# A change to a kernel

A Trainium2 kernel in raw Bass. Each change is traced through the code before it is run; then its result is given, and at the end why.

## The inputs

From the reference program:

~~~python
D_MODEL = 1024
BATCH = 1
SEQ = 512
DEPTH = 1
HEAD_DIM = 64
N_ATT_HEADS = 12
ATT_WIDTH = N_ATT_HEADS * HEAD_DIM
DILATED_PATTERNS = ((128, 1), (512, 4), (2048, 16))
ATT_BLOCK = 128
SSM_EXPAND = 2
SSM_INNER = SSM_EXPAND * D_MODEL
SSM_HEAD_DIM = 64
SSM_HEADS = SSM_INNER // SSM_HEAD_DIM
SSM_GROUPS = 8
SSM_STATE = 128
SSM_CONV = 4
SSM_CHUNK = 128
CONV_DIM = SSM_INNER + 2 * SSM_GROUPS * SSM_STATE
FFN_HIDDEN = 4 * D_MODEL
N_BRANCHES = 2
IN_SPLITS = (ATT_WIDTH, ATT_WIDTH, ATT_WIDTH, SSM_INNER, CONV_DIM, SSM_HEADS, N_BRANCHES * D_MODEL)
IN_PROJ_WIDTH = sum(IN_SPLITS)
RMS_EPS = 1e-6
D_MIX = D_MODEL
D_CONV = D_MIX // 2
D_RET = D_MIX - D_CONV
N_RET_HEADS = 4
RET_HEAD_DIM = D_RET // N_RET_HEADS
CONV_WIDTH = 31
CHUNK = 128
D_FF = ((8 * D_MODEL // 3 + 255) // 256) * 256
D_PLE = 256
ROPE_BASE = 10000.0
EPS = 1e-6
D_IN = 2 * D_CONV + 4 * D_RET
_drawn_inputs = setup_inputs
def setup_inputs(seed=0):
    out = dict(first_inputs(seed))
    for name, value in second_inputs(seed + 1).items():
        if name != "x":
            out[name + "_2"] = value
    return out
def setup_inputs(seed=0):
    import zlib
    import numpy as np
    out = dict(_drawn_inputs(seed))
    spreads = {}
    factors = {'b_gate': 8.0,
     'mix_pre_norm_2': 6.559,
     'conv_dw_b_2': 22.25,
     'conv_ln_w_2': 46.185,
     'conv_ln_b_2': 46.036,
     'mix_post_norm_2': 33.197,
     'ffn_pre_norm_2': 41.984,
     'ffn_post_norm_2': 174.815,
     'ple_post_norm_2': 200.0}
    for name, (base, spread) in spreads.items():
        noise = np.random.default_rng([zlib.crc32(name.encode()), seed]).standard_normal(out[name].shape)
        drawn = base * np.exp(spread * noise) if base else spread * noise
        out[name] = __import__('jax').numpy.asarray(drawn.astype(out[name].dtype))
    for name, factor in factors.items():
        out[name] = (out[name] * factor).astype(out[name].dtype)
    return out
~~~

## The kernel

This version passes the check below. Parts that the changes do not touch are left out, as marked.

~~~python
from collections import namedtuple
import numpy as np
import concourse.bass as bass
from concourse import mybir
F32 = mybir.dt.float32
F32R = mybir.dt.float32r
ALU = mybir.AluOpType
ACT = mybir.ActivationFunctionType
P = 128
T = 512
D = 1024
C8 = D // P
# ... lines 13 to 20 left out
HPG = S_HEADS // GROUPS
# ... lines 22 to 50 left out
MIX2_ORDER += [(part, h) for h in range(R_HEADS) for part in ("q2", "k2", "v2", "g2")]
# ... lines 52 to 59 left out
CONV_TAPS = [(0, t) for t in range(1, 11)]
CONV_TAPS += [tap for t in range(1, 21) for tap in ((0, t + 10), (1, t))]
CONV_TAPS += [(1, t) for t in range(21, 25)]
CONV_TAPS += [tap for t in range(1, 7) for tap in ((1, t + 24), (2, t))]
CONV_TAPS += [(2, t) for t in range(7, 13)]
CONV_TAPS += [tap for t in range(1, 19) for tap in ((2, t + 12), (3, t))]
CONV_TAPS += [(3, t) for t in range(19, CONV31)]
ROW = {("ret", 0): 0, ("ret", 1): 1, ("ret", 2): 2, "ln": 3, ("ret", 3): 4}
ROW_AT = {n: (8, 12, 48) if n == ROW["ln"] else (0, 4, 40) for n in ROW.values()}
R_BANK, R_OFF = (4, 5, 7, 5), (0, 0, 0, 3 * P)
LAST_TAP = [CONV_TAPS.index((c, CONV31 - 1)) for c in range(D_CONV // P)]
# ... lines 71 to 96 left out
for _name, _n in (("pre1", 8), ("post1", 8), ("fpre1", 8), ("fpost1", 8), ("gate_b", 16), ("ssm_norm", 16),
                  ("d_skip", 16), ("conv4", GROUPS * 4 * (CONV4 + 1)),
                  ("pre2", 8), ("post2", 8), ("fpre2", 8), ("fpost2", 8), ("ple", 8),
                  ("conv31", 4 * (CONV31 + 1)), ("ln_w", 4), ("ln_b", 4),
# ... lines 101 to 140 left out
def block_program(nc, weights, x, p, vectors, constants, att_tables, ret_tables, acs_dram, out):
    base = (nc.sbuf_base + 63) // 64 * 64
    top = [base]
    def place(name, shape, dt=F32, at=None):
        size = 4 * int(np.prod(shape[1:]))
        offset = top[0] if at is None else at
        if at is None:
            top[0] += (size + 31) // 32 * 32
        return nc.alloc_sbuf_tensor_at(name, shape, dt, offset=offset)
# ... lines 150 to 161 left out
    half = place("half", [P, 32])
# ... lines 163 to 165 left out
    tiny = place("tiny", [P, 64])
# ... lines 167 to 172 left out
    work = top[0] + (u_at - top[0]) % 2048
    K = 1024
    y = place("y", [P, 2 * GROUPS, T], at=work)
    y_lo = place("y_lo", [P, 2 * GROUPS, T], F32R, at=work)
    dist = place("dist", [P, 2 * T], at=work)
    bias = place("bias", [P, 2, T], at=work + 4 * K)
    att_hi = place("att_hi", [P, PAIRS, T], F32R, at=work + 8 * K)
    att_lo = place("att_lo", [P, PAIRS, T], F32R, at=work + 20 * K)
    x_hi = place("x_hi", [P, C8, T], F32R, at=work + 8 * K)
    x_lo = [place(f"x_lo{n}", [P, C8 // 2, T], F32R, at=work + (24, 64)[n] * K) for n in range(2)]
    x_factor = place("x_factor", [P, T], at=s_at)
    m_at = work + 32 * K
    att_acc = place("att_acc", [P, C8, T], at=m_at)
    mix_hi = place("mix_hi", [P, C8, T], F32R, at=m_at)
    logits = place("logits", [P, 4, T], at=m_at)
    p_t = place("p_t", [P, 4, QB, P], at=m_at + 8 * K)
    g_at = work + 48 * K
    post = place("post", [P, 8, T], at=g_at)
    hd = place("hd", [P, 8, P], at=g_at + 8 * K)
    acs_h = place("acs_h", [S_HEADS, T], at=g_at + 12 * K)
    zz = place("zz", [P, 4, T], at=g_at + 16 * K)
    y_hi = place("y_hi", [P, 2 * GROUPS, T], F32R, at=g_at)
    xd = place("xd", [P, QB, 2 * P], at=g_at + 24 * K)
    xw = place("xw", [P, QB, 2 * P], at=g_at + 28 * K)
    k_t = [place(f"k_t{n}", [P, T], at=g_at + (24 + 2 * n) * K) for n in range(2)]
    q_t = [place(f"q_t{n}", [P, T], at=g_at + (28 + 2 * n) * K) for n in range(2)]
    tail = g_at + 32 * K
    b_tok = place("b_tok", [P, QB, P], at=tail)
    v_tok = place("v_tok", [P, QB, P], at=tail)
    states = place("states", [P, 3, 2 * P], at=tail + 2 * K)
    v_t = place("v_t", [P, T], at=tail + 2 * K)
    gm = place("gm", [P, QB, P], at=tail + 5 * K)
    mix_lo = [place("mix_lo0", [P, C8 // 2, T], F32R, at=tail), place("mix_lo1", [P, C8 // 2, T], F32R, at=s_at)]
    bc = place("bc", [P, HPG, T], at=xs_at)
    decay = place("decay", [P, HPG, T], at=xs_at + 8 * K)
    th = place("th", [P, 2, T], at=s_at)
    y_g = place("y_g", [P, 2, T], at=s_at + 4 * K)
    v_at = work + 40 * K
    v_hi = place("v_hi", [P, C8, T], F32R, at=v_at)
    v_lo = place("v_lo", [P, C8, T], F32R, at=v_at + 16 * K)
    t_at = work + 72 * K
    tmp = place("tmp", [P, 2, T], at=t_at)
    p_raw = place("p_raw", [P, 2, T], at=t_at + 12 * K)
    wide = place("wide", [P, C8, T], at=v_at + 16 * K)
    ffn_acc = place("ffn_acc", [P, C8, T], at=work)
    glu = place("glu", [P, 8, T], at=v_at)
    cat31 = place("cat31", [P, 4, T + CONV31 - 1], at=work)
    cv = place("cv", [P, 4, T], at=work + 8704)
    rt = place("rt", [P, 6, T], at=work + 17 * K)
    r_at = work + 29 * K
    r_q = place("r_q", [P, T], at=r_at)
    r_k = place("r_k", [P, T], at=r_at + 2 * K)
# ... lines 225 to 230 stand in the diff
    r_vtok = place("r_vtok", [P, QB, P], at=t_at + 8 * K)
    r_s = place("r_s", [P, QB * (QB + 1) // 2 * P], at=t_at + 10 * K)
    r_o = place("r_o", [P, T], at=t_at + 15 * K)
    x_scale = place("x_scale", [P, T], at=t_at + 17 * K)
    S_OFF = [0, 512, 896, 1152]
    early = {}
    for _name, _first, _places in (("ffn", UNIT0["ffn"], (16, 24, 48)), ("mix2", UNIT0["mix2"], (30, 72, 80)),
                                   ("swiglu", UNIT0["swiglu"], (16, 24, 32))):
        for _j, _k in enumerate(_places):
            early[_first + _j] = (place(f"{_name}_hi{_j}", [P, TILES * P], F32R, at=work + _k * K)[:],
                                  place(f"{_name}_lo{_j}", [P, TILES * P], F32R, at=work + (_k + 4) * K)[:])
        for _u, _slot in ((_first + 3, _first % RING), (_first + 4, (_first + 3) % RING)):
            early[_u] = (w_hi[:, _slot, :], w_lo[:, _slot, :])
    def halves(u, slot):
        if isinstance(u, int) and u in early:
            return early[u]
        return w_hi[:, slot, :], w_lo[:, slot, :]
    h_hi = place("h_hi", [P, H2, T], F32R, at=work)
    h_lo = place("h_lo", [P, H2, T], F32R, at=work + 44 * K)
    gate = place("gate", [P, 3, T], at=work + 16 * K)
    gate_t = place("gate_t", [P, 3, T], at=work + 22 * K)
    h_tmp = place("h_tmp", [P, T], at=work + 88 * K)
    h_scale = place("h_scale", [P, T], at=cst_at + 4 * 3 * P)
    pj = place("pj", [P, C8, T], at=work)
    ple_tanh = place("ple_tanh", [P, 2, T], at=t_at)
    ps = [nc.alloc_psum_tensor(f"bank{i}", [P, T], F32) for i in range(8)]
    ms, rb = ps[2], ps[3]
    rb_half = (ps[3][:, 0:H], ps[6][:, H:T])
    rb_last = (ps[3][:, 0:H], ps[4][:, H:T])
    two_tail = [ps[b][:].rearrange("p (a n) -> p a n", a=2) for b in (4, 6)]
    one_tail = [ps[b][:, 0:H] for b in (5, 7)]
    sems = {}
    def sem(name):
        if name not in sems:
            sems[name] = nc.alloc_semaphore(name)
        return sems[name]
    landed = [sem(f"slot_landed{s}") for s in range(RING)]
    x_landed = [sem(f"x_landed{c}") for c in range(C8 // 2)]
    hi_done, lo_done, slot_inside = sem("hi_done"), sem("lo_done"), sem("slot_ended_inside_output")
    out_ready = [sem("out_ready0"), sem("out_ready1"), None, sem("out_ready3"), None, None, None, sem("out_ready7")]
    out_free = [sem("out_free0"), sem("out_free1"), None, sem("out_free3"), None, None, None, sem("out_free7")]
    sq_ready, sq_used = sem("sq_ready"), sem("sq_used")
    var_ready, sd_ready = sem("var_ready"), sem("sd_ready")
    factor_ready, rb_ready = sem("factor_ready"), sem("rb_ready")
    n_ready, u_hi_ready, u_ready = sem("n_ready"), sem("u_hi_ready"), sem("u_ready")
    x_ready = sem("x_ready")
    def v(name, k=0, n=1):
        return vec[:, VEC[name] + k:VEC[name] + k + n]
    def chunk(a, c):
        return a(c) if callable(a) else a[:, c, :]
# ... lines 281 to 298 left out
    with block:
# ... lines 300 to 334 left out
        def _(pool):
# ... lines 336 to 381 left out
            for u in range(mix0, glu1):
                low_halves(u)
                for h in range(R_HEADS):
# ... lines 385 to 390 left out
                    if h < R_HEADS - 2 and u == JOBS["g2", h + 1].unit + RING:
# ... lines 392 to 403 left out
        def _(pe):
# ... lines 405 to 767 left out
            def unit2(name, between={}, apart=0, bank=None):
                job = JOBS[name]
                pe.wait_ge(lo_done, job.unit + 1)
                pe.wait_ge(out_free[job.bank], job.m + 1 - apart)
                for t in range(TILES):
                    if t in between:
                        between[t]()
                    last = exact(ps[job.bank if bank is None else bank][:], job.unit % RING, t, u_hi[:, t, :], u_lo[:, t, :],
                                 t == 0, t == TILES - 1, job.unit)
                last.then_inc(out_ready[job.bank], 1)
# ... lines 778 to 804 left out
            def spread(bank, factor):
                pe.wait_ge(sem("row_factor"), factor + 1)
# ... lines 807 to 810 left out
            def ret_spread(h):
                spread(6, ROW["ret", h]).then_inc(sem("ret_rb"), 1)
            def conv_mean(c0, c1):
                for c in range(c0, c1):
                    pe.wait_ge(sem("conv_done"), max(c + 1, 3))
                    last = mm(ps[2][:], ones, cv[:, c, :], start=(c == 0), stop=(c == 3))
                if c1 == 4:
                    last.then_inc(sem("mean_sum"), 1)
            def conv_squares(c0, c1):
                pe.wait_ge(sem("centred"), 4)
                for c in range(c0, c1):
                    pe.wait_ge(sem("centred_squared"), c + 1)
                    for t in range(QB):
                        last = mm(ps[2][:, t:t + 1], ln_t[:, c, t * P:(t + 1) * P], ones[:, 0:1],
                                  start=(c == 0 and t == 0), stop=(c == 3), skip_group_check=True)
                if c1 == 4:
                    last.then_inc(sem("ln_summed"), 1)
            def out2_chunk(n):
                c = OUT2_CHUNKS[n]
                if c >= 4:
                    pe.wait_ge(sem("ret_split"), c - 3)
                else:
                    pe.wait_ge(sem("conv_split"), c + 1)
                for j in range(3):
                    job = JOBS["out2", j]
                    if n == 0:
                        pe.wait_ge(lo_done, job.unit + 1)
                        if job.bank < 2:
                            pe.wait_ge(out_free[job.bank], job.m + 1)
                        else:
                            pe.wait_ge(sem("conv_done"), 4)
                    last = exact(ps[job.bank][:], job.unit % RING, c, v_hi[:, c, :], v_lo[:, c, :], n == 0, n == C8 - 1)
                    if n == C8 - 1:
                        last.then_inc(out_ready[job.bank], 1)
            four_units(Turn("mix2"), 24, "fpost1")
            unit2(("a", 2), {2: lambda: wide_sum("pre2"), 6: lambda: stat_broadcast(STATS["pre2"][1])}, 2, SIXTH)
            unit2(("b", 2), {}, 2, FIFTH)
            unit2(("a", 3))
            unit2(("b", 3))
            last_head = R_HEADS - 1
            for h in range(R_HEADS):
                unit2(("q2", h), {2: lambda: ret_spread(h - 2)} if h > 1 else {})
                if h:
                    ret_scores(h - 1)
                    values_turn(h - 1)
                unit2(("k2", h))
                if h:
                    ret_values(h - 1)
                unit2(("v2", h))
                if h:
# ... lines 861 to 867 stand in the diff
            conv_squares(0, 2)
            out2_chunk(0)
            conv_squares(2, 4)
            ret_values(last_head)
# ... lines 872 to 881 stand in the diff
                if job.bank < 2:
                    pe.wait_ge(out_free[job.bank], job.m + 1)
                for t in range(TILES):
                    last = exact(ps[job.bank][:], job.unit % RING, t, v_hi[:, t, :], v_lo[:, t, :], t == 0, t == TILES - 1)
                last.then_inc(out_ready[job.bank], 1)
            halved_tail("post2", JOBS["out2", 0].unit, v_hi, v_lo)
            four_units(Turn("swiglu"), 40, "post2")
            apart_unit(Turn("swiglu", 1), 0, FIFTH, {2: lambda: wide_sum("fpre2"),
                                                     6: lambda: stat_broadcast(STATS["fpre2"][1])})
            apart_unit(Turn("swiglu", 1), 1, SIXTH)
            for j in range(2, 4):
                unit(Turn("swiglu", 1), j, j % 2, j // 2, u_hi, u_lo)
            with pe.Fori(2, H2 // 2) as i:
                turn = Turn("swiglu", i)
                for j in range(4):
                    unit(turn, j, j % 2, j // 2, u_hi, u_lo)
            q, k = STATS["fpost2"]
            for i in range(2):
                turn = Turn("down2", i)
                for n in range(4):
                    for s in range(3):
                        chunks = range(s * TILES, min(H2, (s + 1) * TILES))
                        unit(turn, 3 * n + s, n % 2, n // 2, h_hi, h_lo,
                             sem("hidden2_ready") if (i, n) == (0, 0) else None, 0,
                             [(t, c) for t, c in enumerate(chunks)], first=(s == 0), last=(s == 2))
            turn = Turn("ple_proj")
            pe.wait_ge(sem("p_split"), 1)
            for n in range(C8):
                if n == 1:
                    stat_sum(q + C8)
                elif n == 3:
                    stat_broadcast(k)
                bank = n % 2
                if n % 4 == 0:
                    pe.wait_ge(lo_done, turn.unit(n // 4) + 1)
                pe.wait_ge(out_free[bank], turn.out(bank, n // 2) + 1)
                for c in range(2):
                    last = exact(ps[bank][:], turn.slot(n // 4), n % 4 * 2 + c, s_hi[:, c, :], s_lo[:, c, :],
                                 c == 0, c == 1)
                last.then_inc(out_ready[bank], 1)
            keep_clock(3, bank=7, cols=3 * P)
            outputs("ple_gate", WHOLE, u_hi, u_lo, u_ready, 56)
            halved_tail("ple", Turn("ple_gate").unit(0), u_hi, u_lo)
            freed(pe, Turn("ple_gate", 1), 0, 0)
            keep_clock(2, bank=0, cols=3 * P)
            half_sum("ple", 1)
            keep_clock(2, bank=0, cols=3 * P)
            half_spread("ple", 1)
        @block.scalar
        def _(act):
# ... lines 932 to 962 left out
            def load_root_table():
                af(tiny[:, 62:63], tiny[:, 63:64], ACT.Sqrt)
# ... lines 965 to 1003 left out
            def raw_high(c):
                act.wait_ge(x_landed[c // 2], 16 if c >= 2 else 32)
                af(x_hi[:, c, :], xs[:, c, :], ACT.Identity, scale=pre1_w[:, c:c + 1]).then_inc(sem("x_hi_done"), 1)
# ... lines 1007 to 1014 left out
            load_root_table()
# ... lines 1016 to 1047 left out
            def q_in(i):
                evict(("q", i), q_t[i % 2][:], scale=-float(HEAD) ** -0.5)
# ... lines 1050 to 1055 left out
            def exponentials(step):
                n = (step % QB + 1) * P
                for h in range(2):
                    block, b = 2 * (step % 2) + h, (2 * step + h) % 8
                    act.wait_ge(sem("logits_done"), 2 * step + h + 1)
                    af(logits[:, block, 0:n], logits[:, block, 0:n], ACT.Exp, scale=-1.0,
                       bias=tiny[:, 8 + b:9 + b], accum_out=tiny[:, 16 + b:17 + b]).then_inc(sem("exp_done"), 1)
# ... lines 1063 to 1071 left out
            def first_tap(g, j):
# ... lines 1073 to 1081 left out
                af(post[:, 4 * (g % 2) + j, :], ps[job.bank][:], ACT.Identity, scale=vec[:, at + CONV4 - 1:at + CONV4],
                   bias=vec[:, at + CONV4:at + CONV4 + 1]).then_inc(sem("first_tap"), 1)
                refill(group_jobs(g)[j])
            def tanh_conv(g, j):
# ... lines 1086 to 1088 left out
                af(th[:, j % 2, :], post[:, 4 * (g % 2) + j, :], ACT.Tanh, scale=0.5).then_inc(sem("tanh_done"), 1)
            def z_tanh(g, j):
# ... lines 1091 to 1094 left out
                af(zz[:, 2 * (g % 2) + j, :], ps[job.bank][:], ACT.Tanh, scale=0.5).then_inc(sem("z_tanh"), 1)
# ... lines 1096 to 1102 left out
            def decays(g, a):
# ... lines 1104 to 1107 left out
                for h in heads:
                    for c in range(QB):
                        w = slice(c * P, (c + 1) * P)
                        last = af(decay[:, h, w], bc[:, h, w], ACT.Relu, scale=-1.0,
                                  bias=heads_t[:, 1, c, g * HPG + h:g * HPG + h + 1])
                    last.then_inc(sem("decay_gap"), 1)
                for h in heads:
                    act.wait_ge(sem("decay_gap"), g * 4 + h + 1)
                    af(decay[:, h, :], decay[:, h, :], ACT.Exp, scale=-1.0).then_inc(sem("decay_exp"), 1)
# ... lines 1117 to 1132 left out
            for step in range(QB * PAIRS):
# ... lines 1134 to 1155 left out
                if step == 2:
                    act.wait_ge(sem("dt_abs"), 1)
                    af(hd[:, 4, :], hd[:, 3, :], ACT.Exp, scale=-1.0).then_inc(sem("dt_exp"), 1)
# ... lines 1159 to 1227 left out
            def gate_a(c):
# ... lines 1229 to 1234 left out
                af(th[:, c % 2, :], ps[job.bank][:], ACT.Tanh, scale=0.5, bias=half[:, c:c + 1])\
                    .then_inc(out_free[job.bank], 1)
                refill(("ga", c))
            def gate_s(c):
# ... lines 1239 to 1242 left out
                af(sq[:, c % 2, :], ps[job.bank][:], ACT.Tanh, scale=0.5, bias=half[:, C8 + c:C8 + c + 1])\
# ... lines 1244 to 1285 left out
            load_root_table()
# ... lines 1287 to 1293 left out
            def high(name, first_x, h, c):
                act.wait_ge(x_ready, first_x + h * C8 + c + 1)
                af(u_hi[:, c, HALF[h]], xs[:, c, HALF[h]], ACT.Identity, scale=v(name, c)).then_inc(u_hi_ready, 1)
# ... lines 1297 to 1352 left out
            def glu_value(n):
                job = JOBS["a", n]
                act.wait_ge(out_ready[job.bank], job.m + 1)
                af(glu[:, 2 * n, :], ps[{1: THIRD, 2: SIXTH}.get(n, job.bank)][:], ACT.Copy, scale=0.5)\
# ... lines 1357 to 1384 left out
            load_root_table()
# ... lines 1386 to 1407 left out
            def glu_tanh(n):
                act.wait_ge(out_free[JOBS["b", n].bank], JOBS["b", n].m + 2)
                af(glu[:, 2 * n + 1, :], glu[:, 2 * n + 1, :], ACT.Tanh, scale=0.5).then_inc(sem("glu_tanh"), 1)
            def conv_seed(c):
# ... lines 1412 to 1414 left out
                af(ps[2 + c % 2][:], cat31[:, c, 0:T], ACT.Identity, scale=conv_weight(c, 0)).then_inc(sem("conv_seeded"), 1)
            def conv_out(c):
                act.wait_ge(sem("tap_done"), LAST_TAP[c] + 1)
                af(cv[:, c, :], ps[2 + c % 2][:], ACT.Identity, bias=conv_weight(c, CONV31)).then_inc(sem("conv_done"), 1)
# ... lines 1419 to 1432 left out
            def gate_tanh(h):
                job = JOBS["g2", h]
# ... lines 1435 to 1437 left out
                af(r_o[:], r_g[:, h % 2, :], ACT.Tanh, scale=0.5).then_inc(sem("r_g_tanh"), 1)
# ... lines 1439 to 1448 left out
            def row_root(n):
                act.wait_ge(sem("row_var"), n + 1)
                var, sd, _ = ROW_AT[n]
                af(tiny[:, sd:sd + QB], tiny[:, var:var + QB], ACT.Sqrt).then_inc(sem("row_sd"), 1)
            def ret_high(h):
                act.wait_ge(sem("ret_normed"), h + 1)
                af(v_hi[:, h + 4, :], r_o[:], ACT.Copy).then_inc(sem("ret_hi"), 1)
            glu_tanh(0)
            act.wait_ge(out_ready[JOBS["a", 2].bank], JOBS["a", 2].m + 1)
            refill(("b", 1))
            conv_seed(0)
            glu_value(2)
            refill(("a", 2))
            glu_tanh(1)
            conv_seed(1)
            refill(("b", 2))
            glu_value(3)
            refill(("a", 3))
            glu_tanh(2)
            refill(("b", 3))
            glu_tanh(3)
            for h in range(R_HEADS):
                head_in("q2", h, r_q)
                if h:
                    values_by_token(h - 1)
                head_in("k2", h, r_k)
                swapped(h)
                if h == 1:
                    conv_out(0)
                    conv_seed(2)
                if h:
                    ret_square(h - 1)
                if h == 3:
                    conv_out(2)
                head_in("v2", h, r_v)
                if h == 3:
                    load_root_table()
                if h:
                    row_root(ROW["ret", h - 1])
                if h < 3:
                    refill(("g2", h))
                if h:
                    ret_high(h - 1)
                if h == 1:
                    conv_out(1)
                    conv_seed(3)
                if h < 3:
                    gate_tanh(h)
            last_head = R_HEADS - 1
            conv_out(3)
            refill(("g2", last_head))
            for c in range(4):
                act.wait_ge(sem("centred"), c + 1)
                af(ln_t[:, c, :], cv[:, c, :], ACT.Square).then_inc(sem("centred_squared"), 1)
            values_by_token(last_head)
# ... lines 1504 to 1528 stand in the diff
                act.wait_ge(out_ready[job.bank], job.m + 1)
                if c < 4:
                    refill(("out2", c))
                square(q + c, c, ps[job.bank][:])
                af(y_u[:, c, :], ps[job.bank][:], ACT.Copy).then_inc(out_free[job.bank], 1)
                if c == 3:
                    for early_unit in range(3):
                        early_split("swiglu", early_unit)
            early_split("swiglu", 3)
            load_root_table()
            two_ready("post2", 0)
            square_two("post2", 0, two_tail[0])
            copy_two("post2", 0)
            one_ready("post2", 0)
            square_one("post2", 0, one_tail[0])
            copy_one("post2", 0)
            half_root("post2", 0)
            high_and_tail("post2", "fpre2", 32)
            second_high("post2", "fpre2", 32, "swiglu", beside=True)
            early_split("swiglu", 5)
            early_split("swiglu", 6)
            stat_root(STATS["fpre2"][1])
            af(tiny[:, 62:63], tiny[:, 63:64], ACT.Tanh)
            def gated_high(i):
                turn = Turn("swiglu", i)
                for n in range(2):
                    ahead(turn, 2 * n)
                    freed(act, turn, 0, n)
                    af(sq[:, 1, :], sq[:, 0, :], ACT.Tanh, scale=0.5).then_inc(sem("gate2_tanh"), 1)
                    ahead(turn, 2 * n + 1)
                    act.wait_ge(sem("hidden2_made"), i * 2 + n + 1)
                    af(h_hi[:, i * 2 + n, :], h_tmp[:], ACT.Copy).then_inc(sem("hidden2_hi"), 1)
            def opening_tanh(n):
                if n:
                    act.wait_ge(sem("opening_scaled"), n)
                else:
                    freed(act, Turn("swiglu", 0), 0, 0)
                af(gate_t[:, n, :], gate[:, n, :], ACT.Tanh, scale=0.5).then_inc(sem("gate2_tanh"), 1)
            def opening_high(n):
                act.wait_ge(sem("hidden2_made"), n + 1)
                af(h_hi[:, n, :], h_tmp[:], ACT.Copy).then_inc(sem("hidden2_hi"), 1)
            ended(act, Turn("swiglu", 1), 0)
            early_split("swiglu", 7)
            for n in range(3):
                opening_tanh(n)
            early_split("swiglu", 8)
            opening_high(0)
            ahead(Turn("swiglu", 1), 2)
            opening_high(1)
# ... lines 1578 to 1580 left out
            af(sq[:, 1, :], sq[:, 0, :], ACT.Tanh, scale=0.5).then_inc(sem("gate2_tanh"), 1)
# ... lines 1582 to 1613 left out
            for c in range(WHOLE):
# ... lines 1615 to 1619 left out
                af(ple_tanh[:, c % 2, :], ps[j % 2][:], ACT.Tanh, scale=0.5).then_inc(out_free[j % 2], 1)
# ... lines 1621 to 1625 left out
            def tanh_two(h):
                two_ready("ple", h)
                af(ple_tanh[:, 1, :].rearrange("p (a n) -> p a n", a=2), two_tail[h], ACT.Tanh, scale=0.5)\
                    .then_inc(sem("tail_tanh"), 1)
            def tanh_one(h):
                one_ready("ple", h)
                af(ple_tanh[:, 0, 0:H], one_tail[h], ACT.Tanh, scale=0.5).then_inc(sem("tail_tanh"), 1)
# ... lines 1633 to 1650 left out
        def _(dve):
            tt, ts, stt = nc.vector.tensor_tensor, nc.vector.tensor_scalar, nc.vector.scalar_tensor_tensor
# ... lines 1653 to 1663 left out
            def factors(width, eps, k, input_var=None):
                if input_var is None:
                    ts(tiny[:, 0:4], ms[:, 0:QB], 1.0 / width, eps, ALU.mult, ALU.add).then_inc(var_ready, 1)
                else:
                    ts(tiny[:, 0:4], ms[:, 0:QB], 1.0 / width, None, ALU.mult)
# ... lines 1669 to 1708 left out
            def factored(name, dst, scale=None):
# ... lines 1710 to 1713 left out
                if scale is None:
                    tt(dst, src, rows, ALU.mult).then_inc(out_free[job.bank], 1)
                else:
                    stt(out=dst, in0=src, scalar=scale, in1=rows, op0=ALU.mult, op1=ALU.mult)\
                        .then_inc(out_free[job.bank], 1)
            def half_var(name, h, eps, input_var):
                at, col = slice(2 * h, 2 * h + 2), slice(52 + 2 * h, 54 + 2 * h)
                dve.wait_ge(sq_used, STATS[name][0] + WHOLE + 2 * h + 2)
                if input_var is None:
                    ts(tiny[:, at], ms[:, at], 1.0 / D, eps, ALU.mult, ALU.add).then_inc(var_ready, 1)
                else:
                    ts(tiny[:, at], ms[:, at], 1.0 / D, None, ALU.mult)
# ... lines 1726 to 1747 left out
            def halved_norm(name, y, scale, n0, eps=EPS, input_var=None, evict=None):
# ... lines 1749 to 1783 left out
                def rest(i):
                    h, c = divmod(i, C8)
                    dve.wait_ge(u_hi_ready, n0 + i + 1)
                    stt(out=u_lo[:, c, HALF[h]], in0=xs[:, c, HALF[h]], scalar=v(scale, c),
# ... lines 1788 to 1807 left out
            nc.vector.memset(half[:], 0.0).then_inc(out_free[1], 1)
# ... lines 1809 to 1825 left out
            ts(half[:, 0:16], v("gate_b", 0, 16), 0.5, None, ALU.mult)
            ts(half[:, 16:32], v("d_skip", 0, 16), 0.5, None, ALU.mult)
# ... lines 1828 to 1835 left out
            def biases(i):
                for h in range(2):
                    stt(out=bias[:, h, :], in0=dist[:, 0:T], scalar=slopes[:, 2 * i + h:2 * i + h + 1],
                        in1=dist[:, T:2 * T], op0=ALU.mult, op1=ALU.add)
                dve.drain()
            def logit(step):
                n = (step % QB + 1) * P
                for h in range(2):
# ... lines 1844 to 1848 left out
                    nc.vector.tensor_tensor_reduce(
                        out=logits[:, block, 0:n], in0=ps[2 + block][:, 0:n], in1=bias[:, h, T - n:T],
                        scale=1.0, scalar=3e38, op0=ALU.add, op1=ALU.min,
                        accum_out=tiny[:, 8 + b:9 + b]).then_inc(sem("logits_done"), 1)
            def normal(step):
                n = (step % QB + 1) * P
                for h in range(2):
# ... lines 1856 to 1859 left out
                    ts(logits[:, block, 0:n], logits[:, block, 0:n], tiny[:, 44 + b:45 + b], None, ALU.mult)\
# ... lines 1861 to 1873 left out
            def dt_parts():
                dve.drain()
                ts(hd[:, 1, :], hd[:, 0, :], 0.0, None, ALU.min)
                ts(hd[:, 2, :], hd[:, 0, :], 0.0, None, ALU.max)
                dve.drain()
                tt(hd[:, 3, :], hd[:, 2, :], hd[:, 1, :], ALU.subtract).then_inc(sem("dt_abs"), 1)
            def dt_ratio():
                dve.wait_ge(sem("dt_exp"), 2)
                ts(hd[:, 1, :], hd[:, 4, :], 2.0, None, ALU.add)
# ... lines 1883 to 1889 left out
                ts(hd[:, 0, :], hd[:, 5, :], 1.0 / 17, None, ALU.mult)
# ... lines 1891 to 1894 left out
            def dt_done():
# ... lines 1896 to 1902 left out
                ts(heads_t[:, 0, :, :], heads(3), 0.125, None, ALU.mult)
# ... lines 1904 to 2045 left out
            def y_gate(g, j):
                dve.wait_ge(sem("y_done"), 2 * g + j + 1)
                skip = half[:, 16 + 2 * g + j:17 + 2 * g + j]
# ... lines 2049 to 2055 left out
            def y_factors(g):
# ... lines 2057 to 2060 left out
                ts(tiny[:, 0:4], tiny[:, 4:8], 1.0 / (2 * P), 4 * EPS, ALU.mult, ALU.add).then_inc(sem("ssm_var"), 1)
# ... lines 2062 to 2068 left out
                ts(tiny[:, 52:56], tiny[:, 52:56], -0.5, 1.5, ALU.mult, ALU.add)
# ... lines 2070 to 2192 left out
            ts(tiny[:, 56:60], ms[:, 0:QB], 1.0 / D, EPS, ALU.mult, ALU.add)
# ... lines 2194 to 2220 left out
            def tables_scaled():
# ... lines 2222 to 2224 left out
                ts(half[:, 0:4], v("ln_b", 0, 4), 0.5, None, ALU.mult)
# ... lines 2226 to 2237 left out
            def taps(first, end):
                for n in range(first, end):
                    c, t = CONV_TAPS[n]
                    if t == 1:
                        dve.wait_ge(sem("conv_seeded"), c + 1)
                    else:
                        dve.wait_ge(sem("tap_done"), CONV_TAPS.index((c, t - 1)) + 1)
                    at = VEC["conv31"] + c * (CONV31 + 1) + t
                    stt(out=ps[2 + c % 2][:], in0=cat31[:, c, t:t + T], scalar=vec[:, at:at + 1], in1=ps[2 + c % 2][:],
                        op0=ALU.mult, op1=ALU.add).then_inc(sem("tap_done"), 1)
# ... lines 2248 to 2254 left out
                dve.wait_ge(sem("sine_part"), 2 * R_HEADS)
                for j, dst in enumerate((rot_q, rot_k)):
                    dve.wait_ge(sem("cosine_part"), 2 * (R_HEADS - 1) + j + 1)
                    tt(dst[:], dst[:], rot_s[:, j, :], ALU.add).then_inc(sem("rotated"), 1)
            def decayed(h):
                for kb, made in ((0, 1), (1, 3), (3, 3), (2, 4)):
                    n = T - kb * P
                    dve.wait_ge(sem("r_scores"), h * 4 + made)
                    stt(out=r_s[:, S_OFF[kb]:S_OFF[kb] + n], in0=ps[R_BANK[kb]][:, R_OFF[kb]:R_OFF[kb] + n],
                        scalar=tiny[:, 56 + kb:57 + kb], in1=rt[:, h + 2, 0:n], op0=ALU.mult, op1=ALU.mult)\
                        .then_inc(sem("decayed"), 1)
            def ret_gate(h):
                job = JOBS["g2", h]
                dve.wait_ge(out_ready[job.bank], job.m + 1)
                tt(r_g[:, h % 2, :], ps[job.bank][:], x_scale[:], ALU.mult).then_inc(out_free[job.bank], 1)
            def ret_silu(h):
                dve.wait_ge(sem("r_g_tanh"), h + 1)
                stt(out=r_g[:, h % 2, :], in0=r_o[:], scalar=1.0, in1=r_g[:, h % 2, :], op0=ALU.add, op1=ALU.mult)
            def row(n, k):
                at = ROW_AT[n][k]
                return tiny[:, at:at + QB]
            def row_var(n, sums, width):
                ts(row(n, 0), sums, 1.0 / width, EPS, ALU.mult, ALU.add).then_inc(sem("row_var"), 1)
            def row_factor(n):
                dve.wait_ge(sem("row_sd"), n + 1)
                nc.vector.reciprocal(row(n, 2), row(n, 1))
                dve.drain()
                stt(out=tiny[:, 52:56], in0=row(n, 2), scalar=-0.5, in1=row(n, 2), op0=ALU.mult, op1=ALU.mult)
                dve.drain()
                tt(tiny[:, 52:56], tiny[:, 52:56], row(n, 0), ALU.mult)
                dve.drain()
                stt(out=row(n, 2), in0=tiny[:, 52:56], scalar=1.5, in1=row(n, 2), op0=ALU.add, op1=ALU.mult)\
                    .then_inc(sem("row_factor"), 1)
            def ret_var(h):
                dve.wait_ge(sem("ret_summed"), h + 1)
                row_var(ROW["ret", h], ps[6][:, 0:QB], P)
            def ret_norm(h):
                dve.wait_ge(sem("ret_rb"), h + 1)
                stt(out=r_g[:, h % 2, :], in0=r_g[:, h % 2, :], scalar=0.5, in1=ps[6][:], op0=ALU.mult, op1=ALU.mult)
                dve.drain()
                tt(r_o[:], r_g[:, h % 2, :], ps[7][:], ALU.mult).then_inc(sem("ret_normed"), 1)
            def ret_rest(h):
                dve.wait_ge(sem("ret_hi"), h + 1)
                tt(v_lo[:, h + 4, :], r_o[:], v_hi[:, h + 4, :].bitcast(F32), ALU.subtract).then_inc(sem("ret_split"), 1)
            def centre(c):
                dve.wait_ge(sem("mean_sum"), 1)
                stt(out=cv[:, c, :], in0=ps[2][:], scalar=-1.0 / D_CONV, in1=cv[:, c, :], op0=ALU.mult, op1=ALU.add)\
                    .then_inc(sem("centred"), 1)
            def ln_scale(c):
# ... lines 2304 to 2312 stand in the diff
                tt(v_lo[:, c, :], cv[:, c, :], v_hi[:, c, :].bitcast(F32), ALU.subtract).then_inc(sem("conv_split"), 1)
            glu_scale(0)
            glu_product(0)
            taps(0, 2)
            glu_scale(1)
            taps(2, 4)
            glu_product(1)
            taps(4, 6)
            glu_scale(2)
            taps(6, 14)
            tables_scaled()
            glu_scale(3)
            taps(14, 16)
            glu_product(2)
            taps(16, 18)
            glu_product(3)
            taps(18, 32)
            rotate(0)
            taps(32, 36)
            ret_gate(0)
            taps(36, 44)
            ret_silu(0)
            decayed(0)
            done = 63
            taps(44, done)
            for h in range(2):
                ret_var(h)
                rotate(h + 1)
                row_factor(ROW["ret", h])
                taps(done, done + 1)
                ret_gate(h + 1)
                ret_norm(h)
                taps(done + 1, done + 7)
                decayed(h + 1)
                ret_silu(h + 1)
                taps(done + 7, done + 27 if h == 0 else 115)
                done += 27
# ... lines 2350 to 2358 stand in the diff
                centre(c)
            ret_gate(3)
            decayed(3)
            ret_silu(3)
            dve.wait_ge(sem("ln_summed"), 1)
# ... lines 2364 to 2384 stand in the diff
                dve.wait_ge(sem("gate2_tanh"), k + 1)
                stt(out=sq[:, 1, :], in0=sq[:, 1, :], scalar=1.0, in1=sq[:, 0, :], op0=ALU.add, op1=ALU.mult)
                dve.drain()
            def hidden(k):
                dve.drain()
                stt(out=h_tmp[:], in0=sq[:, 1, :], scalar=0.5, in1=h_scale[:], op0=ALU.mult, op1=ALU.mult)\
                    .then_inc(sem("hidden2_made"), 1)
                dve.wait_ge(sem("hidden2_hi"), k + 1)
                tt(h_lo[:, k, :], h_tmp[:], h_hi[:, k, :].bitcast(F32), ALU.subtract)\
                    .then_inc(sem("hidden2_ready"), 1)
                dve.drain()
            def opening_scaled(k):
                ready(Turn("swiglu", k // 2), 0, k % 2)
                scaled = tt(gate[:, k, :], ps[(0, THIRD, FIFTH)[k]][:], h_scale[:], ALU.mult)
                if k == 0:
                    scaled.then_inc(out_free[0], 3)
                else:
                    scaled.then_inc(sem("opening_scaled"), 1)
            def opening_gated(k):
                dve.wait_ge(sem("gate2_tanh"), k + 1)
                stt(out=sq[:, 1, :], in0=gate_t[:, k, :], scalar=1.0, in1=gate[:, k, :], op0=ALU.add, op1=ALU.mult)
                dve.drain()
                ready(Turn("swiglu", k // 2), 1, k % 2)
                product = tt(sq[:, 1, :], sq[:, 1, :], ps[(1, FOURTH, SIXTH)[k]][:], ALU.mult)
                if k == 0:
                    product.then_inc(out_free[1], 3)
                hidden(k)
            def gated(i, n):
                turn = Turn("swiglu", i)
                ready(turn, 0, n)
                tt(sq[:, 0, :], ps[0][:], h_scale[:], ALU.mult).then_inc(out_free[0], 1)
                silu_gate(i * 2 + n)
                ready(turn, 1, n)
                tt(sq[:, 1, :], sq[:, 1, :], ps[1][:], ALU.mult).then_inc(out_free[1], 1)
                hidden(i * 2 + n)
            for k in range(3):
                opening_scaled(k)
            for k in range(3):
                opening_gated(k)
            gated(1, 1)
            with dve.Fori(2, H2 // 2) as i:
                gated(i, 0)
                gated(i, 1)
            for c in range(C8):
                sum_squares(STATS["fpost2"][0], c)
            for bank in range(2):
                dve.wait_ge(out_free[bank], OUT0["ple_proj"][bank] + 1)
            stat("fpost2")
            def out_scaled(c):
                if c < C8:
# ... lines 2435 to 2494 left out
def weight_stream(w):
# ... lines 2496 to 2539 left out
    for part, i in MIX2_ORDER:
# ... lines 2541 to 2544 left out
        else:
            columns(w_in2, 2 * D_CONV + ("q2", "k2", "v2", "g2").index(part) * 512 + i * P)
# ... lines 2547 to 2559 left out
def feature_vectors(w):
    vec = np.zeros((P, NVEC), np.float32)
    def put(name, a, at=0):
        a = a.reshape(-1, P).T
        vec[:, VEC[name] + at:VEC[name] + at + a.shape[1]] = a
    for name, key in (("pre1", "norm_mix_pre_w"), ("post1", "norm_mix_post_w"), ("fpre1", "norm_ffn_pre_w"),
# ... lines 2566 to 2568 left out
                      ("ln_w", "conv_ln_w_2"), ("ln_b", "conv_ln_b_2")):
        put(name, w[key][0])
    put("d_skip", np.repeat(w["d_skip"][0], HEAD))
    taps = np.concatenate([w["conv_w"][0], w["conv_b"]])
    for g in range(GROUPS):
        for j, c in enumerate((2 * g, 2 * g + 1, 16 + g, 24 + g)):
            vec[:, VEC["conv4"] + (4 * g + j) * 5:VEC["conv4"] + (4 * g + j + 1) * 5] = taps[:, c * P:(c + 1) * P].T
    taps = np.concatenate([w["conv_dw_w_2"][0], w["conv_dw_b_2"]])
    for c in range(4):
        vec[:, VEC["conv31"] + c * 32:VEC["conv31"] + (c + 1) * 32] = taps[:, c * P:(c + 1) * P].T
# ... lines 2579 to 2581 left out
def shape_constants():
# ... lines 2583 to 2600 left out
    ret = np.zeros((P, 6, T), np.float32)
    ret[:, 0] = np.cos(ang)
    ret[:, 1] = np.sin(ang) * np.where(i < 64, -1.0, 1.0)[:, None]
    rel = np.arange(T)[None, :] - i[:, None]
    for h in range(R_HEADS):
        log_g = np.log(np.float32(1.0 - 2.0 ** (-5.0 - h)))
        ret[:, 2 + h] = np.where(rel >= 0, np.exp(np.float64(log_g) * np.maximum(rel, 0)), 0.0) * 128.0 ** -0.5
    return cst, tables, ret
# ... lines 2609 to 2628 left out
~~~

## The check

Each version is built for the chip and then run in the instruction-level simulator with its race detector on. The run must end, and the outputs must be finite and agree with the reference within bounds. A version can fail by a data race, a semaphore race, a deadlock, NaN or inf, wrong values, a read of memory that it has not written, or a refusal by the build. The simulator fills memory that was never written with NaN and refuses most reads of bytes that still belong to an earlier tile.

## Change 1, to the kernel above

~~~diff
--- before.py
+++ after.py
@@ -225,6 +225,7 @@
     r_v = place("r_v", [P, T], at=r_at + 4 * K)
     r_g = place("r_g", [P, 2, T], at=r_at + 6 * K)
     ln_t = place("ln_t", [P, 4, T], at=work)
+    ln_b = place("ln_b", [P, 4, T], at=work + 17 * K)
     rot_q = place("rot_q", [P, T], at=t_at)
     rot_k = place("rot_k", [P, T], at=t_at + 2 * K)
     rot_s = place("rot_s", [P, 2, T], at=t_at + 4 * K)
@@ -861,7 +862,7 @@
                     ret_sum(h - 1)
                 if h < last_head:
                     unit2(("g2", h))
-            unit2(("g2", last_head), {3: lambda: ret_spread(last_head - 1), 5: lambda: conv_mean(0, 3)})
+            unit2(("g2", last_head), {6: lambda: ret_spread(last_head - 1), 7: lambda: conv_mean(0, 3)})
             conv_mean(3, 4)
             ret_scores(last_head)
             values_turn(last_head)
@@ -872,10 +873,11 @@
             spread(2, ROW["ln"]).then_inc(sem("ln_rb"), 1)
             ret_sum(last_head)
             out2_chunk(1)
-            out2_chunk(2)
-            ret_spread(last_head)
-            for n in range(3, C8):
+            for n in range(2, C8 - 1):
                 out2_chunk(n)
+                if n == 5:
+                    ret_spread(last_head)
+            out2_chunk(C8 - 1)
             for c in range(3, WHOLE):
                 job = JOBS["out2", c]
                 pe.wait_ge(lo_done, job.unit + 1)
@@ -1504,25 +1506,25 @@
             gate_tanh(last_head)
             load_root_table()
             row_root(ROW["ln"])
+            af(tiny[:, 60:61], tiny[:, 63:64], ACT.Tanh)
             ret_square(last_head)
-            row_root(ROW["ret", last_head])
             def ln_tanh(c):
                 act.wait_ge(sem("ln_scaled"), c + 1)
                 af(ln_t[:, c, :], cv[:, c, :], ACT.Tanh, scale=0.5, bias=half[:, c:c + 1]).then_inc(sem("ln_tanh"), 1)
-                act.wait_ge(sem("ln_tanh"), c + 1)
-                af(cv[:, c, :], cv[:, c, :], ACT.Identity, scale=0.5, bias=half[:, c:c + 1]).then_inc(sem("ln_biased"), 1)
             def conv_high(c):
                 act.wait_ge(sem("conv_silu"), c + 1)
                 af(v_hi[:, c, :], cv[:, c, :], ACT.Copy).then_inc(sem("conv_hi"), 1)
             ln_tanh(0)
             ln_tanh(1)
             conv_high(0)
-            ret_high(last_head)
             ln_tanh(2)
             conv_high(1)
             ln_tanh(3)
+            load_root_table()
             conv_high(2)
+            row_root(ROW["ret", last_head])
             conv_high(3)
+            ret_high(last_head)
             q, _ = STATS["post2"]
             for c in range(WHOLE):
                 job = JOBS["out2", c]
@@ -2304,9 +2306,13 @@
                 dve.wait_ge(sem("ln_rb"), 1)
                 stt(out=cv[:, c, :], in0=cv[:, c, :], scalar=v("ln_w", c), in1=ps[2][:], op0=ALU.mult, op1=ALU.mult)\
                     .then_inc(sem("ln_scaled"), 1)
+            def ln_bias(c):
+                dve.drain()
+                ts(ln_b[:, c, :], cv[:, c, :], 0.5, half[:, c:c + 1], ALU.mult, ALU.add)
             def conv_silu(c):
-                dve.wait_ge(sem("ln_biased"), c + 1)
-                stt(out=cv[:, c, :], in0=ln_t[:, c, :], scalar=1.0, in1=cv[:, c, :], op0=ALU.add, op1=ALU.mult)\
+                dve.wait_ge(sem("ln_tanh"), c + 1)
+                dve.drain()
+                stt(out=cv[:, c, :], in0=ln_t[:, c, :], scalar=1.0, in1=ln_b[:, c, :], op0=ALU.add, op1=ALU.mult)\
                     .then_inc(sem("conv_silu"), 1)
             def conv_rest(c):
                 dve.wait_ge(sem("conv_hi"), c + 1)
@@ -2350,9 +2356,8 @@
             ret_var(2)
             taps(115, 117)
             row_factor(ROW["ret", 2])
-            taps(117, 119)
+            taps(117, len(CONV_TAPS))
             ret_norm(2)
-            taps(119, len(CONV_TAPS))
             rotate(3)
             rotated_last()
             for c in range(4):
@@ -2364,21 +2369,25 @@
             row_var(ROW["ln"], ps[2][:, 0:QB], D_CONV)
             row_factor(ROW["ln"])
             ln_scale(0)
+            ln_bias(0)
             ln_scale(1)
+            conv_silu(0)
+            ln_bias(1)
             ret_var(3)
             ln_scale(2)
-            ln_scale(3)
-            row_factor(ROW["ret", 3])
-            conv_silu(0)
-            ret_norm(3)
             conv_rest(0)
             conv_silu(1)
+            ln_bias(2)
+            ln_scale(3)
             conv_rest(1)
+            conv_silu(2)
+            ln_bias(3)
+            conv_rest(2)
+            row_factor(ROW["ret", 3])
+            conv_silu(3)
+            ret_norm(3)
+            conv_rest(3)
             ret_rest(3)
-            conv_silu(2)
-            conv_rest(2)
-            conv_silu(3)
-            conv_rest(3)
             halved_norm("post2", y_u, "fpre2", 40)
             keep_scale("fpre2", h_scale)
             def silu_gate(k):
~~~

### Trace

1. Hunks in order.
- New SBUF name `ln_b`, [P,4,T], at work+17K.
- PE: inside the last `g2` unit, `ret_spread(2)` moves from t=3 to 6 and `conv_mean(0, 3)` from 5 to 7 (banks 6 and 2).
- PE: `ret_spread(last_head)` moves from after `out2_chunk(2)` to after n=5.
- ACT: a dummy Tanh into `tiny[:, 60:61]`. The `ln_biased` Identity is removed. `row_root(ROW["ret", 3])` and `ret_high(3)` move later, with a `load_root_table()` before `conv_high(2)`.
- DVE: new `ln_bias`; `conv_silu` waits on `ln_tanh` and reads `ln_b`.
- DVE: `ret_norm(2)` moves behind every tap.
- DVE: the tail is reordered.

2. Space of `ln_b`. It is 4·512·4 = 8 KiB, bytes 17408 to 25600 from work. `cv` starts at 8704 and ends at 16896, so there is no overlap. `rt` spans 17K to 29K, and `ln_b` covers `rt[:, 0]` to `rt[:, 3]`. Does anyone still read those? `decayed(3)` reads `rt[:, 5]` (27K to 29K), outside. Rotations use the cosine and sine rows; `rotated_last` waits `sine_part` 8 and `cosine_part` 8 on DVE before `centre`. `decayed(0)` and `decayed(1)` are older DVE work. The old tables are dead by `ln_bias(0)`.

3. The next tenant is the early swiglu halves: hi0 at 16K to 20K, lo0 at 20K to 24K, hi1 at 24K to 28K. ACT writes hi0 at c == 3 of the output loop, after `conv_high(3)` waited `conv_silu` 4. That increment belongs to the last reader of `ln_b`. The low halves derive from the high ones, though their Pool lines are left out. Closed for the printed writers.

4. `ln_bias(c)` computes 0.5·cv + half[c], with half[0:4] = 0.5·`ln_b` vector from `tables_scaled`. The removed Identity used the same scale and bias. Then (tanh+1)·that is the same SiLU. The operands are SBUF fp32 on VectorE; the [P,1] scalar is legal there, and the other scalar is an immediate.

5. Same-engine hazards. The Trainium skill's VectorE page warns that a same-engine read after write needs more than queue order. `ln_scale(0)` writes cv[0], `ln_bias(0)` drains and then reads it. `conv_silu(0)` waits `ln_tanh` 1 and drains before reading `ln_b[0]`. Its write to cv[0] comes after ACT's tanh read (the wait) and after `ln_bias` (the drain). c=1: `ln_scale(1)`, `conv_silu(0)`, drain, `ln_bias(1)`. c=3: `ln_scale(3)`, `conv_rest(1)`, `conv_silu(2)`, drain, `ln_bias(3)`; then `conv_rest(2)`, `row_factor`, drain, `conv_silu(3)`. Every c is written before it is read.

6. ACT against DVE, counts:
- `ln_tanh(0)` needs ln_scaled 1 and `ln_tanh(1)` needs 2; DVE gives the second before `conv_silu(0)`.
- `conv_high(0)` needs conv_silu 1, and `ln_tanh(2)` needs ln_scaled 3, given before `conv_rest(0)`.
- `conv_rest(0)` needs conv_hi 1. `conv_high(1)` needs conv_silu 2, whose `ln_tanh` 2 is already met.
- `ln_tanh(3)` needs ln_scaled 4, before `conv_rest(1)`, which needs conv_hi 2.
- `conv_high(2)` needs conv_silu 3, given before `row_factor(ret 3)`.
- `row_root(ret 3)` needs row_var 5, given by `ret_var(3)` earlier, and gives row_sd 5.
- `conv_high(3)` needs conv_silu 4. `ret_high(3)` needs ret_normed 4, issued before `conv_rest(3)`.
No cycle between the two engines alone.

7. Is `ret_var(3)` fed? It waits `ret_summed` 4, from `ret_sum(last_head)`, before `out2_chunk(1)`. ACT issues `ret_square(3)` before `ln_tanh(0)`. Fed.

8. PE's moved spread. `ret_norm(3)` waits `ret_rb` 4, which now comes after n=5. DVE blocks there with `conv_rest(0..2)` issued but `conv_rest(3)` and `ret_rest(3)` not. So chunks n=3, 4, 5 must be among 0, 1, 2. If chunk 3 (conv_split 4) or 7 (ret_split 4) stood at n ≤ 5, PE and DVE would wait on each other.

9. What fixes `OUT2_CHUNKS`? Its definition is left out. In the earlier kernel `ret_spread(last_head)` followed n=2 while `ret_norm(3)` preceded `conv_rest(0)`, so the first three are 4, 5, 6. The rest is an order of 0, 1, 2, 3, 7. With 0, 1, 2, 3, 7 the spread falls before chunk 3, where DVE needs it: the factor follows `conv_rest(2)` and the norm precedes `conv_rest(3)`. With 7 at n=5, as the old DVE order (`ret_rest(3)` before `conv_silu(2)`) might suggest, it would hang. The printed lines do not decide; the placement fits the first order exactly.

10. PE's earlier move. `ret_spread(2)` at t=6 waits row_factor 3, from `row_factor(ret 2)` on DVE before the final taps; no tap waits on PE. `conv_mean(0, 3)` at t=7 waits conv_done 3, from `conv_out(2)`, which ACT issues before head 3's `v2`. LAST_TAP[2] is a DVE tap; its chain starts from `conv_seed(2)` on ACT, and the DVE work queued ahead of it waits on PE only for work issued before the last `g2` unit. TILES is 8 (early halves sit 4 KiB apart), so keys 6 and 7 both run.

11. `ret_norm(2)` behind all taps. Can bank 6 or 7 be overwritten sooner? `ret_scores(3)` writes bank 7 for kb=2 and depends on the rotated head 3, incremented by `rotated_last` after `ret_norm(2)` on DVE. `ret_values(3)` and `ret_sum(3)` come after `decayed(3)`. `conv_out(3)` sits after `ret_high(2)`, so `conv_mean(3, 4)` waits a little longer; `ret_norm(2)` needs only the spread at t=6, issued earlier. Fine.

12. Late reads of banks 6 and 7 by `ret_norm(3)`: the tail banks 4 to 7 are written after chunk 7 waited ret_split 4, which follows that norm. `ln_scale(3)` reads bank 2; the third out2 job in a bank above 1 waits only conv_done 4, its bank unseen, a condition the change leaves alone, while `ln_scale` on bank 2 also existed during those chunks.

13. Small names. `tiny[:, 60:61]` lies outside 56:60, 52:56 and 62:64 as printed; hidden uses of column 60 are unseen. row_var and row_sd keep the order ret 0, 1, 2, ln, ret 3, and row slots 0:4, 4:8, 40:44 are idle after `ret_norm(2)`.

14. Weighing. Every printed hazard closes. The riskiest new access is `ln_b` over `rt`, closed by `rotated_last`'s waits on `sine_part` and `cosine_part`. The one open point is chunk order against the n == 5 spread, a possible hang. The forecast is a pass, with that hang as the main alternative.

Verdict before the run: it passes the check (chance of passing: 69 in 100).

### Result

The version passed the check. It also gave the right result on a Trainium2 chip.

## Why change 1 passed

A near version failed with a data race:

~~~text
RaceCondition: Single-core race (core 0)
READ(ln_b_117) without proper synchronization with prior op WRITE(ln_b_117) which is DVE instruction #1297, but this READ is only synchronized with DVE instructions through #1296.
Prior Instruction I-13841 : DVE TensorScalarPtr out=[dt.float32@ln_b_117_set:[[2048, 128], [1, 512]]] in=[dt.float32@cv_110_set:[[2048, 128], [1, 512]], 0.5, dt.float32@half_58_set:[[32, 128], [1, 1]]] op0=AluOpType.mult reverse0=False op1=AluOpType.add reverse1=False apply_transpose=False is_tensor_scalar_addr=False is_scalar_tensor_tensor=False is_tensor_tensor_scan=False negate_second_output=False 
[cut]
~~~

From that version to this one:

~~~diff
--- before.py
+++ after.py
@@ -2312,4 +2312,5 @@
             def conv_silu(c):
                 dve.wait_ge(sem("ln_tanh"), c + 1)
+                dve.drain()
                 stt(out=cv[:, c, :], in0=ln_t[:, c, :], scalar=1.0, in1=ln_b[:, c, :], op0=ALU.add, op1=ALU.mult)\
                     .then_inc(sem("conv_silu"), 1)
~~~

The new access most easily broken is `conv_silu(c)` reading `ln_b[:, c, :]`, which `ln_bias(c)` wrote on the same engine with no semaphore. The wait `dve.wait_ge(sem("ln_tanh"), c + 1)` does not cover that write. ACT's `ln_tanh(c)` waits only `ln_scaled`, which `ln_scale(c)` increments before `ln_bias(c)` issues. The drain inside `ln_bias` stands before its write, so it orders only older work. The line that orders the write is the `dve.drain()` in `conv_silu`; only for c = 3 do the drains inside `row_factor` already stand between write and read.

The near version lacks exactly that line. Its message names the write (in `cv`, 0.5, `half`; out `ln_b`) as #1297 and the read as synchronized only through #1296. The trip is likely c = 0, where only `ln_scale(1)` lies between write and read; the message prints no offset.

The rule comes from the message together with the code: a same-engine read needs a drain or a covering wait after the write. The Trainium skill's VectorE page agrees that queue order is not enough, but says one intervening DVE op removed the stale read it measured. Each `conv_silu(c)` has at least one such op before it, so harm from the near version on a chip is unclear and not run.

The new `ln_b` over `rt` raised no fault: the waits in `rotated_last` cover the cosine and sine rows, and the printed readers of `rt[:, 2]` and `rt[:, 3]`, `decayed(0)` and `decayed(1)`, are older DVE work, which the drain in `ln_bias` orders before its write; and the PE spread after n == 5 did not deadlock.

The trace in hindsight. The forecast was right. Step 5 decided it: for c = 0 and c = 3 it pairs the `ln_bias(c)` write with the drain in `conv_silu(c)` before the read. It does not say why `ln_tanh` alone would fall short, though it lists the drain as needed. Steps 8 and 9 rested on the left-out `OUT2_CHUNKS`; the pass settles that neither chunk 3 nor chunk 7 stands at n ≤ 5, because DVE gives conv_split 4 and ret_split 4 only after `ret_norm(3)`. Steps 3, 12 and 13 also leaned on unprinted lines (Pool's low halves, the third out2 bank, other uses of `tiny` column 60); the pass raised no fault there in the simulator.

To carry over. When a value moves from another engine onto VectorE and is read back there, check that a drain or wait placed after the write covers it; a wait on an engine that was released before that write does not.
